# A change to a kernel

A Trainium2 kernel in raw Bass. Each change is traced through the code before it is run; then its result is given, and at the end why.

## The inputs

From the reference program:

~~~python
D_MODEL = 1024
BATCH = 1
SEQ = 1024
DEPTH = 1
DEC_BATCH = 8
DEC_SEQ = 1
PAST_LEN = 256
PAGE_SIZE = 128
N_HEADS = 8
HEAD_DIM = 64
ATT_WIDTH = N_HEADS * HEAD_DIM
IDX_HEADS = 4
IDX_DIM = 64
TOPK_MAX = 256
Q_BLOCK = 128
N_BUCKETS = 32
MAX_DISTANCE = 128
SSM_WIDTH = 512
GROUP = 16
N_GROUPS = SSM_WIDTH // GROUP
STATE_DIM = 64
DT_MIN = 0.001
DT_MAX = 0.1
D_FF = 4 * D_MODEL
CONV_W = 3
EPS = 1e-6
SPLITS = (ATT_WIDTH, ATT_WIDTH, ATT_WIDTH, IDX_HEADS * IDX_DIM, IDX_DIM, IDX_HEADS, SSM_WIDTH, D_MODEL, D_MODEL)
IN_WIDTH = sum(SPLITS)
kernel_name = "dsa_s5_gated_hybrid_step"
~~~

The reference program's inputs, by name, type and shape:

~~~text
x_prompt: float32 [1, 1024, 1024]
x_sample: float32 [8, 1, 1024]
cache_k: float32 [1, 20, 128, 8, 64]
cache_v: float32 [1, 20, 128, 8, 64]
cache_kidx: float32 [1, 20, 128, 64]
state_ssm_re: float32 [1, 8, 32, 64]
state_ssm_im: float32 [1, 8, 32, 64]
state_conv: float32 [1, 8, 2, 8192]
page_table: int32 [8, 2]
rel_bias: float32 [32, 8]
w_in: float32 [1, 1024, 4420]
g_pre_mix: float32 [1, 1024]
g_post_mix: float32 [1, 1024]
lam_re: float32 [1, 32, 64]
lam_im: float32 [1, 32, 64]
log_dt: float32 [1, 32]
b_re: float32 [1, 32, 64, 16]
b_im: float32 [1, 32, 64, 16]
c_re: float32 [1, 32, 16, 64]
c_im: float32 [1, 32, 16, 64]
d_skip: float32 [1, 512]
w_glu: float32 [1, 512, 512]
b_glu: float32 [1, 512]
w_att_out: float32 [1, 512, 1024]
w_ssm_out: float32 [1, 512, 1024]
w_o: float32 [1, 1024, 1024]
g_pre_ffn: float32 [1, 1024]
g_post_ffn: float32 [1, 1024]
w_up: float32 [1, 1024, 8192]
conv_w: float32 [1, 3, 8192]
conv_b: float32 [1, 8192]
w_down: float32 [1, 4096, 1024]
~~~

## The kernel

This version passes the check below. Parts that the changes do not touch are left out, as marked.

~~~python
from collections import namedtuple
from contextlib import ExitStack
import itertools
import math
import numpy as np
import concourse.bass as bass
from concourse import mybir
ALU = mybir.AluOpType
ACT = mybir.ActivationFunctionType
AX = mybir.AxisListType
F32 = mybir.dt.float32
F32R = mybir.dt.float32r
I32 = mybir.dt.int32
P = 128
# ... lines 15 to 17 left out
NS = 8
# ... lines 19 to 25 left out
JH, ID = 4, 64
TOPK = 256
PAST, PAGE = 256, 128
SK = PAST + 1
STOPK = SK // 4
# ... lines 31 to 45 left out
def project(pe, ps, slot, wh, wl, xh, xl, kt, m=P, first=True, last=True, cs=range(3)):
# ... lines 47 to 52 left out
def thirds(ps, slot, m=P):
# ... lines 54 to 72 left out
class SsmParameters:
# ... lines 74 to 99 left out
    def load_small(self, sp, g):
        for q, src in enumerate((g.lam_re, g.lam_im)):
            for half in range(2):
                sp.dma_start(self.lam_st[:, q, half, :], src).then_inc(self.par_in, 16)
# ... lines 104 to 108 left out
    def load_large(self, sp, g):
# ... lines 110 to 112 left out
        for q, (lo_, hi_) in enumerate(((g.c_re, g.c_im), (g.c_im, g.c_re))):
            for half, src in enumerate((lo_, hi_)):
                sp.dma_start(self.c_st[:, q, :, half * ST:(half + 1) * ST],
# ... lines 116 to 121 left out
        ps = g.ps
# ... lines 123 to 128 left out
        ps = g.ps
# ... lines 130 to 136 left out
        ps, steps = g.ps, [0]
        def step(ins):
            ins.then_inc(self.steps, 1)
            steps[0] += 1
            dve.wait_ge(self.steps, steps[0])
# ... lines 142 to 211 left out
        for dst, bank in ((self.c_x, 3), (self.c_s, 2)):
# ... lines 213 to 242 left out
def phase_mix(nc, g):
    GB, NBATCH = 4, NG // 4
    US0 = 32
    with ExitStack() as ctx:
        sb = lambda n, s, d=F32: ctx.enter_context(nc.sbuf_tensor("j_" + n, s, d))
        ps, par = g.ps, g.par
# ... lines 249 to 368 left out
        def _(sp):
# ... lines 370 to 427 left out
            for v in range(NU):
# ... lines 429 to 449 left out
                if v == 1:
                    par.load_large(sp, g)
                    for q, parts in enumerate(((g.state_re, g.state_im), (g.state_im, g.state_re))):
                        for half, src in enumerate(parts):
                            rows = src.rearrange("s g p -> (s g) p").rearrange("(t r) p -> r t p", r=P)
                            sp.dma_start(st[:, :, q, half * ST:(half + 1) * ST], rows).then_inc(st_in, 16)
# ... lines 456 to 469 left out
                if v == UK:
                    sp.wait_ge(last_copied, 1)
                    for half, (pd, sd) in enumerate(((g.ssm_re_prompt, g.ssm_re_sample), (g.ssm_im_prompt, g.ssm_im_sample))):
                        cs = slice(half * ST, (half + 1) * ST)
# ... lines 474 to 477 left out
                    sp.dma_start(g.kidx_prompt.rearrange("(i p) c -> p i c", p=P),
                                 kw_tok[:, 0:NT, 0:ID]).then_inc(kw_out, 16)
                    sp.dma_start(g.kidx_sample, kw_tok[0:NS, NT, 0:ID]).then_inc(kw_out, 16)
# ... lines 481 to 493 left out
            def step(ins):
                ins.then_inc(pool_step, 1)
                steps[0] += 1
                pool.wait_ge(pool_step, steps[0])
# ... lines 498 to 568 left out
        def _(act):
# ... lines 570 to 602 left out
            def evacuate(v, c):
# ... lines 604 to 607 left out
                if kind == "kw":
                    act.activation(g.kiT2[ID:P, cs], ps[0:ID, t % 2, 0:CH], ACT.Copy)
                if kind in ("u", "v") and c == 0:
# ... lines 611 to 613 left out
                    elif kind == "v":
# ... lines 615 to 768 left out
        def _(dve):
            steps = [0]
            def step(ins):
                ins.then_inc(dve_step, 1)
                steps[0] += 1
                dve.wait_ge(dve_step, steps[0])
# ... lines 775 to 791 left out
            def search(n):
                for _ in range(n):
# ... lines 794 to 798 left out
                    elif b >= 0:
# ... lines 800 to 820 left out
            def accumulate(s):
# ... lines 822 to 824 left out
                for e in range(2):
                    w = kw_tok[:, i, ID + h0 + e:ID + h0 + e + 1]
# ... lines 827 to 932 left out
        def _(pe):
# ... lines 934 to 999 left out
            def score(s):
# ... lines 1001 to 1005 left out
                pe.matmul(ps[:, 6, 0:n], g.qiT[0:ID, h0 // 2, i * P:(i + 1) * P], g.kwT[0:ID, c:c + n],
                          start=True, stop=True)
                pe.matmul(ps[:, 7, 0:n], g.qiT[ID:P, h0 // 2, i * P:(i + 1) * P], g.kiT2[ID:P, c:c + n],
# ... lines 1009 to 1094 left out
            def y_products(b):
                s = b % 2
                pe.wait_ge(x_ready, b + 1)
                pe.wait_ge(mi_in, 16 * L * (b + 1))
                if b == 0:
                    pe.wait_ge(st_copied, 1)
                for q in range(GB):
                    o = ps[:, 3, q * P:(q + 1) * P]
                    pe.matmul(o, u[:, q, 0:P], mi[:, q, :], start=True, stop=False)
                    pe.matmul(o, xall[:, q, 0:NC], cl[:, s, q, 1:L + 1, :].rearrange("p l c -> p (l c)"),
                              start=False, stop=True)
                for q in range(GB):
                    o = ps[0:NS, 5, q * GC:(q + 1) * GC]
                    pe.matmul(o, u[:, q, P:P + NS], mi[:, q, P - GC:P], start=True, stop=False)
                    mm = pe.matmul(o, x0[:, :, b * GB + q], cl[:, s, q, 1, :], start=False, stop=True)
                mm.then_inc(y_done, 1)
            def y_turn(b):
                pe.wait_ge(y_gelu, b + 1)
                if b:
                    pe.wait_ge(y_copied, b)
                else:
                    pe.wait_ge(tok_copied, 4)
                for l in range(L):
                    pe.transpose(psf[0:GB * GC, 6 * BANK + l * P:6 * BANK + (l + 1) * P], y[:, l, :], g.ident[:, :])
                pe.transpose(ps[0:GB * GC, 3, 0:NS], ys, g.ident[0:NS, 0:NS]).then_inc(y_turned, 1)
            def q_turn():
                pe.wait_ge(evac, 3 * UK)
                pe.wait_ge(x_ready, NBATCH)
                for m in range(4):
                    mm = pe.transpose(ps[0:NS, 2, m * P:(m + 1) * P], g.qT[:, m, NP:T], g.ident[:, :])
                mm.then_inc(q_turned, 1)
            def last_turn():
                pe.wait_ge(x1_ready, 1)
                pe.transpose(ps[0:NG, 4, 0:P], x_last, g.ident[:, :])
                for t in range(2):
                    mm = pe.transpose(ps[:, 5, t * P:(t + 1) * P],
                                      x1[:, 4 * t:4 * t + 4, :].rearrange("p s g -> p (s g)"), g.ident[:, :])
                mm.then_inc(last_turned, 1)
            pe.wait_ge(ident_in, 16)
            for i in range(3):
                x_turn(i)
            for v, c in thirds_of:
                third(v, c)
            turn(len(turned_units) - 1)
DIST = 383
def bucket_of_distance():
    exact = NB // 2
    def bucket(n):
        return n if n < exact else min(NB - 1, exact + int(math.log(n / exact) / math.log(128 / exact) * (NB - exact)))
    return [bucket(max(n, 0)) for n in range(1024)]
def phase_attention(nc, g, mix_sems):
    with ExitStack() as ctx:
        sb = lambda n, s, d=F32: ctx.enter_context(nc.sbuf_tensor("t_" + n, s, d))
        ps, sem = g.ps, lambda n: g.sem("t_" + n)
        psf = ps[:, :, :].rearrange("p b c -> p (b c)")
        NLG = 4
        NPAIR = NT * H // 2
        TB, TRING, YB = 4, 3, 7
        vv = sb("v", [P, NT, AW])
        mask01 = sb("mask01", [P, P + 2 * P])
        mb = sb("mb", [P, 2, NP])
        lg = sb("lg", [P, NLG, NP])
        pt = sb("pt", [P, 2, 2, NP])
        rq = sb("rq", [P, 2, 2, HD])
        rb = sb("rb", [P, 2, P])
        yn = sb("yn", [P, 2, P])
        qm, wcol, wtmp, m8 = (sb("qm", [P, NS // 2, NS * JH]), sb("wcol", [NS * JH, 1]), sb("wtmp", [NS * JH, NS]),
                              sb("m8", [NS, 8]))
        kx_st = sb("kx", [P, 2, NS, ID])
        sc32, sel = kx_st[0:NS * JH, :, :, :].rearrange("p q b c -> p (q b c)")[:, 0:SK], g.sel
        mx, nmx, den, rden = (sb(n, [P, NT * H]) for n in ("mx", "nmx", "den", "rden"))
        v0_in, v_in, m_ready, mb_done = (sem(n) for n in ("v0_in", "v_in", "m_ready", "mb_done"))
        s_done, l_done, nmx_done, e_done, r_done, rq_done, turned, y_done, yn_done, yh_done, yl_done = (
            sem(n) for n in ("s_done", "l_done", "nmx_done", "e_done", "r_done", "rq_done", "turned", "y_done",
                             "yn_done", "yh_done", "yl_done"))
        pt_done = [sem(f"pt_done{e}") for e in range(2)]
        tab_in, kx_in, next_in, kept = (sem(n) for n in ("tab_in", "kx_in", "next_in", "kept"))
        qm_ready, ix_turned, ix_copied, ix_w, ix_read, ix_done, ix_ready, ix_summed, ix_taken, ix_step = (
            sem("ix_" + n) for n in ("qm_ready", "turned", "copied", "w", "read", "done", "ready", "summed",
                                     "taken", "step"))
# ... lines 1175 to 1181 stand in the diff
        halves = [k for n in range(NPAIR)
                  for k in [(n, e, f) for f in range(1 + (n // 4 >= 4)) for e in range(2)] + [(n, 0, SPREAD)]]
        turn_no = {k: t for t, k in enumerate(halves)}
# ... lines 1185 to 1191 stand in the diff
            return sum(1 for k in halves[:turn_no[n, e, f] + 1] if copier(*k) == copier(n, e, f))
        def half(n, e, f):
            js = blocks(n, f)
            return pt[:, n % 2, e, js[0] * P:(js[-1] + 1) * P], ps[:, bank(turn_no[n, e, f]), 0:len(js) * P]
        def blocks(n, f):
            i = n // 4
            return range(4 * f, min(i + 1, 4 * f + 4))
        def bank(t):
            return TB + t % TRING
        @block.sync
        def _(sp):
            v_tok = g.v_prompt.rearrange("(i p) c -> p i c", p=P)
            sp.dma_start(g.table[:, :], g.page_table.rearrange("b n -> (b n)").unsqueeze(0)).then_inc(tab_in, 16)
            sp.dma_start(vv[:, 0:1, :], v_tok[:, 0:1, :]).then_inc(v0_in, 16)
            for dst, src in ((g.jsel[ID:ID + JH, :], g.c_jsel), (g.ownT32[:, :], g.c_own32)):
                sp.dma_start(dst, src).then_inc(const_in, 16)
            sp.wait_ge(tab_in, 16)
            for b in range(NS):
                if b == 2:
                    sp.dma_start(vv[:, 1:NT, :], v_tok[:, 1:NT, :]).then_inc(v_in, 16)
                for q in range(2):
                    page = sp.value_load(g.table[0:1, 2 * b + q:2 * b + q + 1], min_val=0, max_val=g.cache_k.shape[0] - 1)
                    sp.dma_start(kx_st[:, q, b, :], g.cache_kidx[bass.ds(page, 1), :, :].rearrange(
                        "a p c -> p (a c)")).then_inc(kx_in, 16)
            for n, (dst, src) in enumerate((
                    (g.own[:, :], g.c_own), (g.ownT64[0:NS * H, :], g.c_own64),
                    (g.ownT64[NS * H:P, :], g.c_own64), (g.hsel[0:NS * H, :], g.c_headsel), (g.hsel[NS * H:P, :], g.c_headsel),
                    (g.rel_s[:, :], g.rel_bias), (g.onehot_s[:, :], g.c_onehot_s),
                    (g.gT[:, :, :], g.d_g), (g.w_glu_st[:, :, :], g.w_glu.rearrange("(k p) n -> p k n", p=P)))):
                sp.dma_start(dst, src).then_inc(next_in, 16)
            sp.dma_start(g.b_l[:, :], g.b_glu.rearrange("(m p) -> p m", p=P), allow_slow_non_contiguous=True).then_inc(next_in, 16)
            sp.wait_ge(kx_in, 16 * 2 * NS)
            sp.wait_ge(next_in, 16 * 10)
        @block.gpsimd
        def _(pool):
            def mask_bias(n, e):
                i, m = divmod(n, 4)
                w, near = (i + 1) * P, min(2 * P, (i + 1) * P)
                if n:
                    pool.wait_ge(l_done, 2 * n + e - 1)
                if m == 0 and w > near:
                    pool.tensor_copy(mb[:, e, 0:w - near], masks[i][:, 0:w - near])
                pool.tensor_tensor(mb[:, e, w - near:w], masks[i][:, w - near:w], g.t8[:, 2 * m + e, 2 * P - near:],
                                   ALU.add).then_inc(mb_done, 1)
            pool.wait_ge(m_ready, 1)
            mask_bias(0, 0)
            mask_bias(0, 1)
            pool.memset(qm[:, :, :], 0.0).then_inc(kept, 1)
            pool.tensor_copy(g.sqi[:, :, :], g.qiT[:, :, NP:T]).then_inc(kept, 1)
            pool.tensor_copy(g.skw[:, :], g.kwT[:, NP:T]).then_inc(kept, 1)
            for n in range(NPAIR):
                if n + 1 < NPAIR:
                    mask_bias(n + 1, 0)
                    mask_bias(n + 1, 1)
                pool.wait_ge(r_done, 2 * n + 2)
                if n >= 2:
                    pool.wait_ge(turned, turn_no[n - 2, 0, SPREAD] + 1)
                pool.tensor_copy(rq[:, n % 2, :, :], over(rden[:, 2 * n:2 * n + 2], HD)).then_inc(rq_done, 1)
        @block.scalar
        def _(act):
            def probs(n, e):
                k, w = 2 * n + e, (n // 4 + 1) * P
                act.wait_ge(nmx_done, k + 1)
                act.activation(lg[:, k % NLG, 0:w], lg[:, k % NLG, 0:w], ACT.Exp,
                               bias=nmx[:, k:k + 1], accum_out=den[:, k:k + 1]).then_inc(e_done, 1)
            def pt_copy(n, e, f):
                dst, src = half(n, e, f)
                act.wait_ge(turned, turn_no[n, e, f] + 1)
                if n >= 2:
                    act.wait_ge(y_done, n - 1)
                act.activation(dst, src, ACT.Copy).then_inc(pt_done[0], 1)
            def r_copy(n):
                act.wait_ge(turned, turn_no[n, 0, SPREAD] + 1)
                if n >= 2:
                    act.wait_ge(yn_done, n - 1)
                act.activation(rb[:, n % 2, :], r_cols(n), ACT.Copy).then_inc(pt_done[0], 1)
            def y_high(n):
                i, m = divmod(n, 4)
# ... lines 1270 to 1282 stand in the diff
                    pt_copy(n - 1, 0, 0)
                if n < NPAIR:
                    probs(n, 1)
                if 1 <= n < NPAIR + 1 and (n - 1) // 4 >= 4:
                    pt_copy(n - 1, 0, 1)
                    pt_copy(n - 1, 1, 1)
                if 1 <= n < NPAIR + 1:
                    r_copy(n - 1)
                if 3 <= n < NPAIR + 3:
                    y_high(n - 3)
        @block.vector
        def _(dve):
            dve.memset(mask01[:, P:2 * P], 0.0)
            dve.tensor_scalar(mask01[:, 0:P], g.nci[:, :], HIDE, None, ALU.mult)
            dve.tensor_scalar(mask01[:, 2 * P:3 * P], g.nci[:, :], HIDE, None, ALU.mult).then_inc(m_ready, 1)
            def logits(n, e):
                k, w = 2 * n + e, (n // 4 + 1) * P
                dve.wait_ge(s_done, k + 1)
                dve.wait_ge(mb_done, k + 1)
                if n >= 2:
                    dve.wait_ge(turned, turn_no[n - 2, e, 1 if (n - 2) // 4 >= 4 else 0] + 1)
                dve.tensor_tensor_reduce(out=lg[:, k % NLG, 0:w], in0=psf[:, e * 1024:e * 1024 + w],
                                         in1=mb[:, e, 0:w], scale=0.125, scalar=-3.0e38, op0=ALU.add, op1=ALU.max,
                                         accum_out=mx[:, k:k + 1]).then_inc(l_done, 1)
                dve.wait_ge(l_done, k + 1)
                dve.tensor_scalar(nmx[:, k:k + 1], mx[:, k:k + 1], -1.0, None, ALU.mult).then_inc(nmx_done, 1)
            def recip(n, e):
                k = 2 * n + e
                dve.wait_ge(e_done, k + 1)
                dve.reciprocal(rden[:, k:k + 1], den[:, k:k + 1]).then_inc(r_done, 1)
            def pt_copy(n):
                dst, src = half(n, 1, 0)
                dve.wait_ge(turned, turn_no[n, 1, 0] + 1)
                if n >= 2:
                    dve.wait_ge(y_done, n - 1)
                dve.tensor_copy(dst, src).then_inc(pt_done[1], 1)
            def y_norm(n):
                dve.wait_ge(y_done, n + 1)
                if n >= 2:
                    dve.wait_ge(yh_done, n - 1)
                    dve.wait_ge(yl_done, n - 1)
                dve.wait_ge(pt_done[0], copies(n, 0, SPREAD))
                dve.tensor_tensor(yn[:, n % 2, :], y_cols(n), rb[:, n % 2, :], ALU.mult).then_inc(yn_done, 1)
            def y_low(n):
                i, m = divmod(n, 4)
                dve.wait_ge(yh_done, n + 1)
                o = g.ya_h[:, m, i * P:(i + 1) * P]
                dve.tensor_tensor(g.ya_l[:, m, i * P:(i + 1) * P], yn[:, n % 2, :], o.bitcast(F32),
                                  ALU.subtract).then_inc(yl_done, 1)
            def spread_queries(e, j):
                r0, h0 = (j % 2) * ID, e * ID
                dst = qm[h0:h0 + ID, :, :].rearrange("p m n -> p (m n)")
                o = e * JH + j
                dve.tensor_copy(dst[:, o:o + (NS * JH + 2 * JH) * (NS // 2 - 1) + 1:NS * JH + 2 * JH],
                                g.sqi[r0:r0 + ID, j // 2, e::2]).then_inc(qm_ready, 1)
            def own_key(e):
                dve.tensor_copy(g.kxT[e * ID:(e + 1) * ID, :, PAST:SK], g.skw[0:ID, e::2].unsqueeze(2)).then_inc(qm_ready, 1)
            steps = [0]
            def step(ins):
                ins.then_inc(ix_step, 1)
                steps[0] += 1
# ... lines 1344 to 1357 stand in the diff
                step(dve.match_replace(out=sel[:, :], in_to_replace=m8[:, :], in_values=sel[:, :], imm_value=TAKEN))
            for n in range(NPAIR + 4):
                if n < NPAIR:
                    logits(n, 0)
                    logits(n, 1)
                if 1 <= n < NPAIR + 1:
                    pt_copy(n - 1)
                if n < NPAIR:
                    recip(n, 0)
                    recip(n, 1)
                if n >= 4:
                    y_low(n - 4)
                if 2 <= n < NPAIR + 2:
                    y_norm(n - 2)
                if n == 0:
                    dve.wait_ge(kept, 3)
                if n < 2 * JH:
# ... lines 1375 to 1387 stand in the diff
            def scores(n):
                i, m = divmod(n, 4)
                w = (i + 1) * P
                if n:
                    pe.wait_ge(l_done, 2 * n)
                for c in range(0, w, BANK):
                    nc_ = min(BANK, w - c)
                    for e in range(2):
                        r = e * HD
                        mm = pe.matmul(psf[:, e * 1024 + c:e * 1024 + c + nc_], g.qT[r:r + HD, m, i * P:(i + 1) * P],
                                       g.kT[r:r + HD, m, c:c + nc_], start=True, stop=True)
                        if c + nc_ == w:
                            mm.then_inc(s_done, 1)
            def ring_free(t):
                if t >= TRING:
                    was = halves[t - TRING]
                    pe.wait_ge(pt_done[copier(*was)], copies(*was))
            def turn(n):
                for f in range(1 + (n // 4 >= 4)):
                    for e in range(2):
                        k, t = 2 * n + e, turn_no[n, e, f]
                        if f == 0:
                            pe.wait_ge(e_done, k + 1)
                        ring_free(t)
                        for q, j in enumerate(blocks(n, f)):
                            mm = pe.transpose(ps[:, bank(t), q * P:(q + 1) * P], lg[:, k % NLG, j * P:(j + 1) * P],
                                              g.ident[:, :])
                        mm.then_inc(turned, 1)
            def spread(n):
                pe.wait_ge(rq_done, n + 1)
                ring_free(turn_no[n, 0, SPREAD])
                pe.matmul(r_cols(n), rq[:, n % 2, :, :].rearrange("p e d -> p (e d)"), g.ident[:, :],
                          start=True, stop=True).then_inc(turned, 1)
            def weigh(n):
                i, m = divmod(n, 4)
                for f in range(1 + (i >= 4)):
                    for e in range(2):
                        pe.wait_ge(pt_done[copier(n, e, f)], copies(n, e, f))
                if n == 0:
# ... lines 1427 to 1434 stand in the diff
                        mm = pe.matmul(y_cols(n)[r:r + HD, :], vv[:, j, h * HD:(h + 1) * HD],
                                       pt[:, n % 2, e, j * P:(j + 1) * P], start=(j == 0), stop=(j == i),
                                       skip_group_check=True)
                mm.then_inc(y_done, 1)
# ... lines 1439 to 1464 stand in the diff
                    weigh(n - 2)
# ... lines 1466 to 1477 stand in the diff
    NTH = 3 * 4
    with ExitStack() as ctx:
        sb = lambda n, s, d=F32: ctx.enter_context(nc.sbuf_tensor("a_" + n, s, d))
        ps, sem = g.ps, lambda n: g.sem("a_" + n)
        gT, wst = g.gT, g.w_glu_st
        wh, wl = sb("wh", [P, 4, SW], F32R), sb("wl", [P, 4, SW], F32R)
        with ExitStack() as after_gate:
            late_v = after_gate.enter_context(nc.sbuf_tensor("a_late_v", [P, 4, 2, AW], F32))
        xh, xl = sb("xh", [P, 4, T], F32R), sb("xl", [P, 4, T], F32R)
        sg = sb("sg", [P, 2, T])
        kk, prod = sb("k", [P, 2, 2, AW]), sb("prod", [P, 2, AW])
        first_v = sb("v", [P, 4, 2, AW])
        qs, ks, vs = (sb(n, [NS, AW]) for n in ("qs", "ks", "vs"))
        pick, q_h, q_l = sb("pick", [NS, NS, P], F32R), sb("q_h", [NS, AW], F32R), sb("q_l", [NS, AW], F32R)
        one, gs0 = sb("one", [BH, 1]), sb("gs0", [P, T])
        lgT = sb("lgT", [P, 2, BH])
        self8, self64, selfc = sb("self8", [NS, H]), sb("self64", [BH, H]), sb("selfc", [BH, 1])
        lg, dmsk = sb("lg", [BH, SK]), sb("dmsk", [BH, SK])
        rel_rep = lg[0:NB, 0:NS * H].rearrange("p (b h) -> p b h", h=H)
        mx, nmx, den, rden = (sb(n, [BH, 1]) for n in ("mx", "nmx", "den", "rden"))
        pself = sb("pself", [BH, NS])
        DIAG = BH + H
        pT = sb("pT", [P, NS * BH + NS * DIAG])
        psT = sb("psT", [NS, BH])
        yb = prod[:, 0, :]
        yf = sb("yf", [P, 4, NS])
        own, ownT64, hsel, rel_t, onehot = g.own, g.ownT64, g.hsel, g.rel_s, g.onehot_s
        row_in, gs_in = sem("row_in"), sem("gs_in")
        k_in = [sem(f"k_in{i}") for i in range(2)]
        v_in = [sem(f"v_in{b}") for b in range(NS)]
        w_hi, w_lo, x_hi, x_lo, third, sig, gated, y_hi, y_lo = (
            sem(n) for n in ("w_hi", "w_lo", "x_hi", "x_lo", "third", "sig", "gated", "y_hi", "y_lo"))
        zero, picked, setup, one_set, q_hi, q_lo = (sem(n) for n in ("zero", "picked", "setup", "one_set", "q_hi", "q_lo"))
        q_spread, k_used, lgt_ready, lg_done, self_ready, self_done, self_read, msk_done, msk_read = (
            sem(n) for n in ("q_spread", "k_used", "lgt_ready", "lg_done", "self_ready", "self_done", "self_read",
                             "msk_done", "msk_read"))
        nmx_done, exp_done, p_ready, p_turned, p_copied, y_done, y_own, y_summed, dv = (
            sem(n) for n in ("nmx_done", "exp_done", "p_ready", "p_turned", "p_copied", "y_done", "y_own", "y_summed", "dve_step"))
        block = ctx.enter_context(nc.Block())
        def q_bank(b):
            return (7, 3, 6)[b % 3]
        def v_page(b, q):
            return first_v[:, b, q, :] if b < 4 else late_v[:, b - 4, q, :]
        @block.sync
        def _(sp):
            for dst, src in ((qs, g.d_qs), (ks, g.k_sample), (vs, g.v_sample)):
                sp.dma_start(dst[:, :], src).then_inc(row_in, 16)
            for b in range(NS):
                pages = [sp.value_load(g.table[0:1, 2 * b + q:2 * b + q + 1], min_val=0, max_val=g.cache_k.shape[0] - 1)
                         for q in range(2)]
                if b >= 2:
                    sp.wait_ge(k_used, b - 1)
                for q in range(2):
                    sp.dma_start(kk[:, b % 2, q, :], g.cache_k[bass.ds(pages[q], 1), :, :].rearrange(
                        "a p c -> p (a c)")).then_inc(k_in[b % 2], 16)
                if b == 1:
                    for m in range(2):
                        g.mw.load(sp, g, m)
            sp.dma_start(gs0[:, :], g.d_gates[:, 8, :]).then_inc(gs_in, 16)
            for b in range(4, NS):
                pages = [sp.value_load(g.table[0:1, 2 * b + q:2 * b + q + 1], min_val=0, max_val=g.cache_v.shape[0] - 1)
                         for q in range(2)]
                if b == 4:
                    sp.wait_ge(third, NTH)
                for q in range(2):
                    sp.dma_start(v_page(b, q), g.cache_v[bass.ds(pages[q], 1), :, :].rearrange(
                        "a p c -> p (a c)")).then_inc(v_in[b], 16)
        @block.gpsimd
        def _(pool):
            def load_v(b):
                pages = [pool.value_load(g.table[0:1, 2 * b + q:2 * b + q + 1], min_val=0, max_val=g.cache_v.shape[0] - 1)
                         for q in range(2)]
                for q in range(2):
                    pool.dma_start(v_page(b, q), g.cache_v[bass.ds(pages[q], 1), :, :].rearrange(
                        "a p c -> p (a c)")).then_inc(v_in[b], 16)
            def y_low(m):
                pool.wait_ge(y_hi, m + 1)
                pool.tensor_tensor(g.ys_l[:, m, :], sg[:, m % 2, :], g.ys_h[:, m, :].bitcast(F32), ALU.subtract).then_inc(y_lo, 1)
            def w_low(m):
                cs = slice(m * P, (m + 1) * P)
# ... lines 1558 to 1560 left out
            pool.tensor_copy(pick[:, :, :], over(own[:, NS * JH::H], P)).then_inc(picked, 1)
# ... lines 1562 to 1576 left out
        def _(act):
# ... lines 1578 to 1614 left out
            for q in range(2):
                act.activation(pT[:, q * NS * BH:q * NS * BH + NS * DIAG].rearrange("p (b x) -> p b x", x=DIAG)[:, :, 0:H],
                               ps[:, 6, PAST + q * BH:PAST + (q + 1) * BH].rearrange("p (b h) -> p b h", h=H), ACT.Copy)
            act.activation(psT[:, :], ps[0:NS, 6, PAST + 2 * BH:PAST + 3 * BH], ACT.Copy).then_inc(p_copied, 1)
        @block.vector
        def _(dve):
            steps = [0]
            def step(ins):
                ins.then_inc(dv, 1)
                steps[0] += 1
                dve.wait_ge(dv, steps[0])
# ... lines 1626 to 1650 left out
            dve.tensor_copy(dmsk[:, :], ps[0:BH, 5, 0:SK]).then_inc(msk_read, 1)
# ... lines 1652 to 1670 left out
            dve.scalar_tensor_tensor(out=lg[:, 0:PAST], in0=ps[0:BH, 6, 0:PAST], scalar=0.125, in1=dmsk[:, 0:PAST],
                                     op0=ALU.mult, op1=ALU.add)
            step(dve.scalar_tensor_tensor(out=lg[:, PAST:SK], in0=selfc[:, :], scalar=0.125, in1=dmsk[:, PAST:SK],
# ... lines 1674 to 1679 left out
            dve.tensor_scalar(pself[:, :], ownT64[0:BH, :], lg[:, PAST:SK], None, ALU.mult).then_inc(p_ready, 1)
# ... lines 1681 to 1687 left out
            yw = ps[:, 6, PAST + 3 * BH:PAST + 3 * BH + 4 * NS].rearrange("p (m b) -> p m b", m=4)
# ... lines 1689 to 1692 left out
        def _(pe):
# ... lines 1694 to 1712 left out
            def self_dots():
                pe.wait_ge(self_ready, 1)
                pe.matmul(ps[0:BH, 4, 0:H], own[:, NS * JH:], self8[:, :], start=True, stop=True).then_inc(self_done, 1)
            pe.wait_ge(setup, 1)
            pe.matmul(ps[0:BH, 5, 0:SK], lg[0:NB, 0:NS * H], onehot[:, :], start=True, stop=False)
            pe.matmul(ps[0:BH, 5, 0:SK], own[:, NS * JH:], g.sel[:, :], start=False, stop=True).then_inc(msk_done, 1)
# ... lines 1719 to 1741 left out
            for q in range(2):
                pe.transpose(ps[:, 6, PAST + q * BH:PAST + (q + 1) * BH], lg[:, q * P:(q + 1) * P], g.ident[0:BH, 0:BH])
            pe.transpose(ps[0:NS, 6, PAST + 2 * BH:PAST + 3 * BH], pself[:, :], g.ident[0:BH, 0:BH]).then_inc(p_turned, 1)
# ... lines 1745 to 1758 left out
            for m in range(4):
                o = PAST + 3 * BH + m * NS
# ... lines 1761 to 1816 left out
    ps, sem = g.ps, lambda n: g.sem("m_" + n)
# ... lines 1818 to 1938 left out
def last_stages(nc, g):
    ps, sem = g.ps, lambda n: g.sem("f_" + n)
# ... lines 1941 to 2587 left out
    def tensor(pe):
# ... lines 2589 to 2594 left out
        def half(j, o, e, c):
# ... lines 2596 to 2604 left out
        def product(j, o, e):
            pe.wait_ge(w_lo, no_lo(j, o))
            half(j, o, e, 0)
            half(j, o, e, 1).then_inc(prod_done, 1)
# ... lines 2609 to 2671 left out
        def turn_x(i):
# ... lines 2673 to 2676 left out
            elif i:
# ... lines 2678 to 2691 left out
        def out_tiles():
# ... lines 2693 to 2705 left out
            for i in range(LEAD, 9):
                pe.wait_ge(z_done, i - 2)
                for k in range(KD):
# ... lines 2709 to 2711 left out
                    elif i == 8:
# ... lines 2713 to 2715 left out
        def downs(it):
            p = it % 3
            pe.wait_ge(t_lo, 8 + it * 2 + 2)
            for m in range(8):
# ... lines 2720 to 2724 left out
                elif d == 1:
# ... lines 2726 to 2863 left out
def build(nc, ins, outs):
# ... lines 2865 to 2881 left out
    with ExitStack() as ctx:
        g.ps = ctx.enter_context(nc.psum_tensor("ps", [P, 8, BANK], F32))
        g.ident = place(ctx, "ident", [P, P])
        g.cw, g.conv0 = place(ctx, "cw", [P, 4, FT]), place(ctx, "conv0", [P, FT, NS])
        with ExitStack() as branches:
            with ExitStack() as att:
# ... lines 2888 to 2905 left out
                g.sqi, g.skw = right("sqi", [P, 2, NS]), right("skw", [68, NS])
                g.own, g.ownT32, g.ownT64 = right("own", [NS, NS * JH + NS * H]), right("ownT32", [NS * JH, NS]), right("ownT64", [P, NS])
                g.hsel, g.jsel = right("hsel", [P, H]), right("jsel", [P, NS * JH])
                g.rel_s, g.onehot_s = right("rel_s", [NB, H]), right("onehot_s", [NB, SK])
                g.b_l = right("b_l", [P, 4])
                with ExitStack() as before_gate:
                    g.gT = place(before_gate, "gT", [P, 4, T], F32, "right")
                    g.w_glu_st = place(before_gate, "w_glu_st", [P, 4, SW], F32, "right")
                    g.sel = place(before_gate, "sel", [NS, SK], F32, "right")
                    g.kxT = place(before_gate, "kxT", [P, NS // 2, SK], F32, "right")
# ... lines 2916 to 2922 left out
def shape_constants():
# ... lines 2924 to 2927 left out
    return {
# ... lines 2929 to 2933 left out
        "c_onehot_s": bucket(PAST - np.arange(SK)),
        "c_own": np.concatenate([np.repeat(own, JH, 1), np.repeat(own, H, 1)], 1),
        "c_own32": np.repeat(own, JH, 0),
        "c_own64": np.repeat(own, H, 0),
        "c_headsel": np.tile(np.eye(H, dtype=f), (NS, 1)),
        "c_jsel": np.tile(np.eye(JH, dtype=f), (1, NS)),
    }
_INS = ["x_prompt", "x_sample", "page_table", "rel_bias"] + PER_LAYER
_OUTS = [
    ("y_prompt", (NP, D), (1, NP, D)), ("y_sample", (NS, D), (NS, 1, D)),
    ("k_prompt", (NP, AW), (1, 1, NP, H, HD)), ("v_prompt", (NP, AW), (1, 1, NP, H, HD)),
    ("kidx_prompt", (NP, ID), (1, 1, NP, ID)),
# ... lines 2946 to 2948 left out
    ("kidx_sample", (NS, ID), (1, NS, 1, ID)),
# ... lines 2950 to 2964 left out
~~~

## The check

Each version is built for the chip and then run in the instruction-level simulator with its race detector on. The run must end, and the outputs must be finite and agree with the reference within bounds. A version can fail by a data race, a semaphore race, a deadlock, NaN or inf, wrong values, a read of memory that it has not written, or a refusal by the build. The simulator fills memory that was never written with NaN and refuses most reads of bytes that still belong to an earlier tile.

## Change 1, to the kernel above

~~~diff
--- before.py
+++ after.py
@@ -1175,7 +1175,8 @@
         const_in = sem("const_in")
         nc.clear_and_free_semaphores(mix_sems)
         block = ctx.enter_context(nc.Block())
-        IX = 9
+        IX = 8
+        YALT = 14
         ROUNDS = STOPK // 8
         masks = [mask01[:, 0:P], mask01[:, P:3 * P]] + list(g.mask)
         SPREAD = 2
@@ -1185,7 +1186,7 @@
         def copier(n, e, f):
             return 1 if (e, f) == (1, 0) else 0
         def y_cols(n):
-            return ps[:, YB, 0:P]
+            return ps[:, 3 if n % 2 and n < YALT else YB, 0:P]
         def r_cols(n):
             return ps[:, bank(turn_no[n, 0, SPREAD]), 0:P]
         def copies(n, e, f):
@@ -1270,13 +1271,12 @@
                 act.wait_ge(yn_done, n + 1)
                 act.activation(g.ya_h[:, m, i * P:(i + 1) * P], yn[:, n % 2, :], ACT.Copy).then_inc(yh_done, 1)
             def index_keys(half):
-                act.wait_ge(ix_turned, 2)
-                act.activation(g.kxT[:, 2 * half:2 * half + 2, 0:PAST], ps[:, 1 + 2 * half, :].rearrange("p (b k) -> p b k", b=2),
+                act.wait_ge(ix_turned, half + 1)
+                act.activation(g.kxT[:, 2 * half:2 * half + 2, 0:PAST], ps[:, 1, :].rearrange("p (b k) -> p b k", b=2),
                                ACT.Copy).then_inc(ix_copied, 1)
             for n in range(NPAIR + 4):
-                if n == IX + 1:
-                    index_keys(0)
-                    index_keys(1)
+                if n in (IX + 1, IX + 2):
+                    index_keys(n - IX - 1)
                 if n < NPAIR:
                     probs(n, 0)
                 if 1 <= n < NPAIR + 1:
@@ -1344,14 +1344,14 @@
                 dve.wait_ge(ix_step, steps[0])
             def index_weights():
                 dve.wait_ge(ix_w, 1)
-                step(dve.tensor_tensor(wtmp[:, :], ps[0:NS * JH, 3, 0:NS], g.ownT32[:, :], ALU.mult))
+                dve.wait_ge(ix_done, 1)
+                step(dve.tensor_tensor(wtmp[:, :], ps[0:NS * JH, 1, SK:SK + NS], g.ownT32[:, :], ALU.mult))
                 dve.tensor_reduce(wcol[:, :], wtmp[:, :], AX.X, ALU.add).then_inc(ix_read, 1)
                 dve.wait_ge(ix_read, 1)
-                dve.wait_ge(ix_done, 1)
                 dve.tensor_scalar(sc32, ps[0:NS * JH, 1, 0:SK], 0.0, wcol[:, 0:1], ALU.max, ALU.mult).then_inc(ix_ready, 1)
             def index_sum():
                 dve.wait_ge(ix_summed, 1)
-                dve.tensor_copy(sel[:, :], ps[0:NS, 3, 0:SK]).then_inc(ix_taken, 1)
+                dve.tensor_copy(sel[:, :], ps[0:NS, 1, 0:SK]).then_inc(ix_taken, 1)
                 dve.wait_ge(ix_taken, 1)
             def take_largest():
                 step(dve.max(m8[:, :], sel[:, :]))
@@ -1375,13 +1375,13 @@
                     spread_queries(*divmod(n, JH))
                 elif n < 2 * JH + 2:
                     own_key(n - 2 * JH)
-                elif n == IX + 3:
+                elif n == IX + 4:
                     index_weights()
-                elif n == IX + 5:
+                elif n == IX + 6:
                     index_sum()
-                elif IX + 6 <= n < IX + 6 + ROUNDS:
+                elif IX + 7 <= n < IX + 7 + ROUNDS:
                     take_largest()
-                elif n == IX + 6 + ROUNDS:
+                elif n == IX + 7 + ROUNDS:
                     dve.tensor_scalar(sel[:, :], sel[:, :], -3.2e38, HIDE, ALU.is_gt, ALU.mult)
         @block.tensor
         def _(pe):
@@ -1427,8 +1427,10 @@
                     pe.wait_ge(v0_in, 16)
                 if n == 4:
                     pe.wait_ge(v_in, 16)
-                if n >= 1:
+                if n > YALT:
                     pe.wait_ge(yn_done, n)
+                elif n >= 2:
+                    pe.wait_ge(yn_done, n - 1)
                 for j in range(i + 1):
                     for e in range(2):
                         r, h = e * HD, 2 * m + e
@@ -1439,26 +1441,29 @@
             def index_turn(half):
                 if half == 0:
                     pe.wait_ge(kx_in, 16 * 2 * NS)
+                else:
+                    pe.wait_ge(ix_copied, 1)
                 for m in range(2):
                     for q in range(2):
                         b = 4 * half + 2 * m
-                        mm = pe.transpose(ps[:, 1 + 2 * half, (2 * m + q) * P:(2 * m + q + 1) * P],
+                        mm = pe.transpose(ps[:, 1, (2 * m + q) * P:(2 * m + q + 1) * P],
                                           kx_st[:, q, b:b + 2, :].rearrange("p b c -> p (b c)"), g.ident[:, :])
                 mm.then_inc(ix_turned, 1)
             def index_scores():
                 pe.wait_ge(ix_copied, 2)
                 pe.wait_ge(const_in, 16 * 2)
                 pe.wait_ge(qm_ready, 2 * JH + 2)
-                pe.matmul(ps[0:NS * JH, 3, 0:NS], g.jsel[ID:ID + JH, :], g.skw[ID:ID + JH, :], start=True, stop=True).then_inc(ix_w, 1)
+                pe.matmul(ps[0:NS * JH, 1, SK:SK + NS], g.jsel[ID:ID + JH, :], g.skw[ID:ID + JH, :], start=True, stop=True).then_inc(ix_w, 1)
                 for m in range(NS // 2):
                     mm = pe.matmul(ps[0:NS * JH, 1, 0:SK], qm[:, m, :], g.kxT[:, m, :], start=(m == 0), stop=(m == NS // 2 - 1))
                 mm.then_inc(ix_done, 1)
             def index_sum():
                 pe.wait_ge(ix_ready, 1)
-                pe.matmul(ps[0:NS, 3, 0:SK], g.ownT32[:, :], sc32, start=True, stop=True).then_inc(ix_summed, 1)
+                pe.matmul(ps[0:NS, 1, 0:SK], g.ownT32[:, :], sc32, start=True, stop=True).then_inc(ix_summed, 1)
             for n in range(NPAIR + 2):
                 if n == 4 * NT // 2:
                     pe.wait_ge(ix_taken, 1)
+                    pe.wait_ge(yn_done, YALT)
                 if n < NPAIR:
                     scores(n)
                 if n >= 2:
@@ -1466,12 +1471,11 @@
                 if 1 <= n < NPAIR + 1:
                     turn(n - 1)
                     spread(n - 1)
-                if n == IX:
-                    index_turn(0)
-                    index_turn(1)
-                elif n == IX + 2:
+                if n in (IX, IX + 1):
+                    index_turn(n - IX)
+                elif n == IX + 3:
                     index_scores()
-                elif n == IX + 4:
+                elif n == IX + 5:
                     index_sum()
 def phase_late(nc, g):
     BH = NS * H
~~~

### Trace

1. Hunks in order.
 - `IX` 9→8, new `YALT = 14`.
 - `y_cols(n)`: bank 3 for odd n < 14, otherwise bank 7.
 - ACT `index_keys(half)`: waits `ix_turned` half + 1, reads only bank 1, called at n = 9 and 10.
 - DVE `index_weights`: `ix_done` wait moved up, weights read from bank 1 columns 257:265. `index_sum` reads bank 1.
 - DVE schedule constants each grow by 1.
 - PE `weigh`: `yn_done` wait relaxed to n - 1 up to n = 14.
 - PE `index_turn`: bank 1 for both halves, half 1 waits `ix_copied` 1.
 - PE `index_scores` and `index_sum`: bank 1 only.
 - PE at n = 16: extra wait `yn_done` ≥ 14.
 - PE index calls at n = 8, 9, 11, 13.

2. Constants. NPAIR = 8·8/2 = 32. `scores` writes columns e·1024 + c, so for n < 16 (w ≤ 512) it uses banks 0 and 2, and for n ≥ 16 also banks 1 and 3. The ring uses banks 4, 5, 6. `ROUNDS` = 64//8 = 8. DVE index calls fall at n = 12, 14, 15..22, 23, the same iterations as with IX = 9 and the old offsets. All are below NPAIR + 4 = 36, so none is skipped.

3. Does `y_cols` parse as intended? `3 if n % 2 and n < YALT else YB` gives n = 1, 3, ..., 13 → bank 3; even n and n ≥ 14 → bank 7. Writer `weigh` and reader `y_norm` both call `y_cols(n)`, so they agree.

4. Can `weigh` overwrite an unread product? `y_norm(n)` raises `yn_done` to n + 1.
 - n = 0 and n = 1 use banks 7 and 3, with no earlier user in this block.
 - n = 2 writes bank 7, last read by `y_norm(0)`; `yn_done` ≥ 1 covers it.
 - n = 7 writes bank 3, last read by `y_norm(5)`; the wait is 6, correct.
 - n = 13 writes bank 3, last read by `y_norm(11)`; the wait is 12, correct.
 - n = 14 writes bank 7, last read by `y_norm(12)`; the wait is 13, correct.
 - n = 15 writes bank 7, last read by `y_norm(14)`. Here n > YALT, so the wait is 15, correct.
 - n = 31 waits 31, as before.
 The boundary at 14 is exact: 14 may still use the looser wait because 13 sits in bank 3.

5. Does anything else lean on the stronger wait? `pt` slot n % 2 is protected by `wait_ge(y_done, n - 1)` in both copiers. `rb` is protected by ACT's `wait_ge(yn_done, n - 1)` in `r_copy`. `yn` is protected by `yh_done` and `yl_done` ≥ n - 1. `rq` is protected by the pool's `turned` wait, and ring banks by `ring_free`. `lg` slots are protected by DVE's `turned` wait. None passes through the removed part. `y_done` may now run one further ahead, but its waits are thresholds on increments from PE alone, whose matmuls complete in program order according to the Trainium skill, "TensorE: Matmul & The Clock Gate".

6. Does bank 3 collide with scores? For n < 16, e = 1 uses only bank 2. `scores(16)` is the first to write bank 3 (columns 1536 up) and follows `pe.wait_ge(yn_done, YALT)`. Value 14 means `y_norm(13)`, the last bank 3 reader, has finished. The DVE logits reads for n < 16 stop at the end of bank 2. Closed.

7. Can that wait deadlock? `y_norm(13)` runs at DVE iteration 15.
 - It needs `y_done` ≥ 14, from `weigh(13)` at PE iteration 15, before the wait.
 - It needs the count from `r_copy(13)`, ACT iteration 14, and `yh_done` and `yl_done` ≥ 12.
 - `y_high(11)` is ACT iteration 14; `y_low(11)` is DVE iteration 15, just ahead of `y_norm(13)`.
 - Earlier in DVE iteration 15: `logits(15)` needs `scores(15)`, `pt_copy(14)` needs `turn(14)` at PE iteration 15, and `recip` needs `probs(15, 1)`. None needs PE iteration 16.
 `ix_taken` comes at DVE iteration 14. Closed.

8. Bank 1 in time order.
 - PE n = 8: `index_turn(0)` fills 512 columns, `ix_turned` = 1.
 - ACT n = 9: waits 1, reads, `ix_copied` = 1.
 - PE n = 9: waits `ix_copied` 1, refills, `ix_turned` = 2.
 - ACT n = 10: waits 2, reads, `ix_copied` = 2.
 - PE n = 11: waits `ix_copied` 2, then writes 257:265 and 0:257.
 - DVE n = 12: waits `ix_w` and `ix_done`, reads both, raises `ix_ready`.
 - PE n = 13: waits `ix_ready`, writes 0:257 on partitions 0:8.
 - DVE n = 14: waits `ix_summed`, copies, `ix_taken`.
 - PE n = 16: waits `ix_taken`, then `scores(16)` writes bank 1.
 Each change of hands has a completion semaphore.

9. Could the PE–ACT handshake lock? PE n = 9 needs ACT's start of iteration 9, which needs PE's end of iteration 8. Before that, PE iteration 8 needs pair 6 copies (ACT and DVE iteration 7), `e_done` 16 (ACT iteration 7) and `rq_done` 8 (DVE iteration 7 through the pool). ACT n = 10 needs PE's end of iteration 9, where `weigh(7)`, `turn(8)` and `spread(8)` need ACT iteration 8 work and the new wait needs `index_keys(0)`. No cycle. `kx_in` comes from SP, whose printed waits there are only on its own DMAs.

10. Does the start flag at 0:257 destroy the weights at 257:265? The first matmul has start and stop, then `start=(m == 0)` clears the bits of bank 1 quadrant 0. The Trainium skill, "PSUM — Partial Sum Buffer", states that only bits are cleared and unwritten bytes keep their readable data. The weight group needs no further accumulation. Products m = 1..3 find the bits of 0:257 set by m = 0 and add. The reverse order would have cleared them only after completion; here the order is safe. Columns end at 265 ≤ 512, fp32 aligned.

11. The weight matmul takes rows 64:68 and its neighbour now writes the same bank with K = 128. Do they count as different row tiles running together? That PSUM page warns about two different row tiles writing one bank. The following product covers all 128 rows, including the group at 64, so it is not a disjoint row tile that can run beside it. The Trainium skill does not give a measured case of this mixed pair, so a small doubt stays. `index_sum` with K = 32 starts only after `ix_ready`, so it has no bank 1 neighbour in flight.

12. Why was `ix_done` moved? DVE reading bank 1 after `ix_w` alone would collide with the four products. The new order puts `wait_ge(ix_done, 1)` ahead of the read, so this closes. `wtmp` and `wcol` still have `step` and `ix_read` between write and read.

13. Operands: `kxT` columns 0:256 come from ACT for pairs 0:2 and 2:4, column 256 from DVE `own_key` at n = 8 and 9. `qm_ready` reaches 10 after DVE n = 9, and PE n = 11 waits for 10. `sc32` overlays `kx_st`, whose last reader `index_turn(1)` precedes `ix_done` on PE. `wtmp` still takes one PSUM and one SBUF input. The bank 3 products keep the 0:64 and 64:128 partition halves in separate quadrants. Closed.

14. Weighing: no fault was found. The riskiest new access is `scores(16)` writing bank 3 after the alternated products, and `pe.wait_ge(yn_done, YALT)` closes it; next comes the weight column sharing bank 1, closed by the moved `ix_done` wait and the bits-only clear. The forecast is a pass, with slight doubt from the mixed row-tile pair in step 11.

Verdict before the run: it passes the check (chance of passing: 93 in 100).

### Result

The version passed the check.

## Why change 1 passed

A near version failed with a data race:

~~~text
PsumBankConflict: PSUM bank conflict (core 0): DVE READ(ps) and the earlier PE WRITE(ps) both use PSUM bank 7, partitions 0-31, and nothing orders them: the earlier instruction is PE instruction #3203 and engine DVE is only synchronized with PE instructions through #3199.
Prior Instruction I-8513 :  PE Matmult wait:S[t_pt_done1]>=2 out=[dt.float32@ps_set+3712:[[4096, 64], [1, 128]]] in=[dt.float32@t_pt_set+2048:[[4096, 128], [1, 128]], dt.float32@t_v_set+128:[[4096, 128], [1, 64]]] start_tensor_calc=True stop_tensor_calc=True tile_size=(128, 64) tile_position=(0, 0) 
[cut]
~~~

From that version to this one (the hunks that bear on the fault; 6 others are left out):

~~~diff
--- before.py
+++ after.py
@@ -1176,5 +1176,6 @@
         nc.clear_and_free_semaphores(mix_sems)
         block = ctx.enter_context(nc.Block())
-        IX = 9
+        IX = 8
+        YALT = 14
         ROUNDS = STOPK // 8
         masks = [mask01[:, 0:P], mask01[:, P:3 * P]] + list(g.mask)
@@ -1186,5 +1187,5 @@
             return 1 if (e, f) == (1, 0) else 0
         def y_cols(n):
-            return ps[:, YB, (n % 2) * P:(n % 2 + 1) * P]
+            return ps[:, 3 if n % 2 and n < YALT else YB, 0:P]
         def r_cols(n):
             return ps[:, bank(turn_no[n, 0, SPREAD]), 0:P]
@@ -1428,5 +1428,7 @@
                 if n == 4:
                     pe.wait_ge(v_in, 16)
-                if n >= 2:
+                if n > YALT:
+                    pe.wait_ge(yn_done, n)
+                elif n >= 2:
                     pe.wait_ge(yn_done, n - 1)
                 for j in range(i + 1):
@@ -1456,8 +1460,9 @@
             def index_sum():
                 pe.wait_ge(ix_ready, 1)
-                pe.matmul(ps[0:NS, 3, 0:SK], g.ownT32[:, :], sc32, start=True, stop=True).then_inc(ix_summed, 1)
+                pe.matmul(ps[0:NS, 1, 0:SK], g.ownT32[:, :], sc32, start=True, stop=True).then_inc(ix_summed, 1)
             for n in range(NPAIR + 2):
                 if n == 4 * NT // 2:
                     pe.wait_ge(ix_taken, 1)
+                    pe.wait_ge(yn_done, YALT)
                 if n < NPAIR:
                     scores(n)
~~~

The riskiest place is a PE product written while DVE still normalises the previous pair's. Odd pairs below `YALT` now use bank 3 and the rest bank 7, so neighbouring pairs up to `weigh(14)` differ in bank. `wait_ge(yn_done, n - 1)` then guards the bank's previous user, two pairs back. From pair 15 neighbours share bank 7, and `if n > YALT:` restores `wait_ge(yn_done, n)`. Bank 3 returns to the scores at n = 16 behind `pe.wait_ge(yn_done, YALT)`, that is, after `y_norm(13)`.

The near version kept both products in bank 7, in column halves `(n % 2) * P`, with only the n - 1 wait. Its message names a PE write at offset 3712 = 7·512 + 128, waiting for `t_pt_done1` ≥ 2 and reading V from column 128. That is the e = 0 product of `weigh(1)`, which had no `yn_done` wait. The DVE read in bank 7 is likely `y_norm(0)`; the cut text does not name it. Disjoint columns do not help: the message goes by bank and partitions, and the Trainium skill's "PSUM — Partial Sum Buffer" says that two engines in one bank and quadrant collide even at disjoint columns. `ps[:, 3 if n % 2 and n < YALT else YB, 0:P]` removes this overlap.

The trace in hindsight. The forecast was right. Step 4 decided it, checking the bank and wait at 2, 7, 13, 14, 15 and 31; step 6 closed the return of bank 3 to the scores, and step 7 showed that the added wait cannot lock. The pass agrees with the bank 1 handshake of steps 8 and 9. Step 11 rested partly on a guess: that a K = 4 product at rows 64:68 and a full-height product in the same bank cannot run as conflicting row tiles. The simulator raised nothing there, but that does not settle the chip; not run on one.

To carry over. When a change relaxes the wait between a PE write and another engine's read of the previous result, check that the two results lie in different PSUM banks, not merely different columns. At the index where the alternation stops, check that the full wait returns.
